# A change to a kernel

A Trainium2 kernel in Tile. Each change is traced through the code before it is run; then its result is given, and at the end why.

## The inputs

From the reference program:

~~~python
D_MODEL = 1024
BATCH = 1
SEQ = 2048
DEPTH = 1
DEC_BATCH = 1
DEC_SEQ = 64
PAST_LEN = 512
CHUNK = 64
D_PLE = 256
D_A = 1024
CONV_W = 3
H_B = 8
K_B = 128
V_B = 128
D_B = H_B * V_B
SPLIT_SIZES = (D_A, D_A, D_A, D_A, H_B * K_B, H_B * K_B, D_B, D_B, D_MODEL, D_MODEL)
N_IN = 4 * D_A + 2 * H_B * K_B + 2 * D_B + 2 * D_MODEL
EPS = 1e-6
QK_SCALE = K_B ** -0.5
kernel_name = 'hybrid_shortconv_hgrn2_stream_step'
_drawn_inputs = setup_inputs
def setup_inputs(seed: int = 0) -> dict:
    key = jax.random.key(seed)
    ks = jax.random.split(key, 20)
    nrm = jax.random.normal
    f32 = jnp.float32
    return {
        'x_prompt': nrm(ks[0], (BATCH, SEQ, D_MODEL), f32),
        'x_sample': nrm(ks[1], (DEC_BATCH, DEC_SEQ, D_MODEL), f32),
        'state_conv': nrm(ks[2], (DEPTH, DEC_BATCH, CONV_W - 1, D_A), f32),
        'state_hgrn': 0.5 * nrm(ks[3], (DEPTH, DEC_BATCH, H_B, K_B, V_B), f32),
        'p_prompt': nrm(ks[4], (DEPTH, BATCH, SEQ, D_PLE), f32),
        'p_sample': nrm(ks[5], (DEPTH, DEC_BATCH, DEC_SEQ, D_PLE), f32),
        'w_in': nrm(ks[6], (DEPTH, D_MODEL, N_IN), f32) * D_MODEL ** -0.5,
        'conv_w': nrm(ks[7], (DEPTH, CONV_W, D_A), f32) * CONV_W ** -0.5,
        'lb_raw': 0.1 * nrm(ks[8], (DEPTH + 1, H_B * K_B), f32),
        'g_pre': 1.0 + 0.05 * nrm(ks[9], (DEPTH, D_MODEL), f32),
        'g_onorm': 1.0 + 0.05 * nrm(ks[10], (DEPTH, D_B), f32),
        'w_a_out': nrm(ks[11], (DEPTH, D_A, D_MODEL), f32) * D_A ** -0.5,
        'w_b_out': nrm(ks[12], (DEPTH, D_B, D_MODEL), f32) * D_B ** -0.5,
        'w_o': nrm(ks[13], (DEPTH, D_MODEL, D_MODEL), f32) * D_MODEL ** -0.5,
        'g_post': 1.0 + 0.05 * nrm(ks[14], (DEPTH, D_MODEL), f32),
        'g_ple': 1.0 + 0.05 * nrm(ks[15], (DEPTH, D_MODEL), f32),
        'w_ple_gate': nrm(ks[16], (DEPTH, D_MODEL, D_MODEL), f32) * D_MODEL ** -0.5,
        'w_ple_proj': nrm(ks[17], (DEPTH, D_PLE, D_MODEL), f32) * D_PLE ** -0.5,
    }
def setup_inputs(seed=0):
    import zlib
    import numpy as np
    out = dict(_drawn_inputs(seed))
    spreads = {}
    factors = {'g_ple': 8.0}
    for name, (base, spread) in spreads.items():
        noise = np.random.default_rng([zlib.crc32(name.encode()), seed]).standard_normal(out[name].shape)
        drawn = base * np.exp(spread * noise) if base else spread * noise
        out[name] = __import__('jax').numpy.asarray(drawn.astype(out[name].dtype))
    for name, factor in factors.items():
        out[name] = (out[name] * factor).astype(out[name].dtype)
    return out
~~~

## The kernel

This version passes the check below. Lines that stand in the diff are not repeated here, as marked.

~~~python
# ... lines 1 to 4 stand in the diff
from concourse.masks import make_identity
from concourse._compat import with_exitstack
F32 = mybir.dt.float32
F32R = mybir.dt.float32r
I32 = mybir.dt.int32
AF = mybir.ActivationFunctionType
ALU = mybir.AluOpType
PSUM = bass.MemoryType.PSUM
P = 128
D = 1024
KB = D // P
NH = 8
CH = 64
SEQ = 2048
DEC = 64
TOK = SEQ + DEC
PLE = 256
EPS = 1e-6
QK_SCALE = 128 ** -0.5
VA, BA, CA, ZA, QQ, FF, IV, ZB, GA, GB = range(10)
W_A, W_B, W_O, W_G = 80, 88, 96, 104
# ... lines 26 to 53 stand in the diff
def hybrid_step(
    ctx: ExitStack,
    tc: tile.TileContext,
    x_tok: bass.AP,
    x_fm: bass.AP,
    p_fm: bass.AP,
    w_blk: bass.AP,
    w_ple: bass.AP,
    vecs: bass.AP,
    hist0: bass.AP,
    s0: bass.AP,
    y_fm: bass.AP,
    conv_p: bass.AP,
    conv_s: bass.AP,
    hgrn_p: bass.AP,
    hgrn_s: bass.AP,
):
# ... lines 71 to 83 stand in the diff
    uid = [0]
    def nm(s):
# ... lines 86 to 92 stand in the diff
    ident = const.tile([P, P], F32, tag="ident", name="ident")
    make_identity(nc, ident)
    ones = const.tile([P, 1], F32, tag="ones", name="ones")
    V.memset(ones, 1.0)
    mhalf = const.tile([P, 1], F32, tag="mhalf", name="mhalf")
    V.memset(mhalf, -0.5)
    caus = const.tile([P, P], I32, tag="caus", name="caus")
    tri = rt(P)
# ... lines 101 to 107 stand in the diff
    for i in range(2):
        t = const.tile([P, NT, P], F32, tag=f"att{i}", name=f"att{i}")
        V.memset(t, 0.0)
        atts.append(t)
    vec = const.tile([P, 9, KB], F32, tag="vec", name="vec")
    G.dma_start(vec, vecs)
    g_pre, g_on, g_post, g_ple = (vec[:, i, :] for i in range(4))
    cw = [vec[:, 4 + i, :] for i in range(3)]
    lb0, lb1 = vec[:, 7, :], vec[:, 8, :]
    lbt = const.tile([P, 4, KB], F32, tag="lbt", name="lbt")
    lb, omlb, nomlb = lbt[:, 0, :], lbt[:, 1, :], lbt[:, 2, :]
    tmp = lbt[:, 3, :]
    V.tensor_tensor(tmp, lb0, lb1, ALU.max)
    V.tensor_tensor(lb, lb0, tmp, ALU.subtract)
    V.tensor_tensor(omlb, lb1, tmp, ALU.subtract)
    A.activation(lb, lb, AF.Exp)
    A.activation(omlb, omlb, AF.Exp)
    V.tensor_tensor(tmp, lb, omlb, ALU.add)
    V.reciprocal(tmp, tmp)
    V.tensor_tensor(lb, lb, tmp, ALU.mult)
    V.tensor_scalar(omlb, lb, -1.0, 1.0, ALU.mult, ALU.add)
    V.tensor_scalar(nomlb, lb, 1.0, -1.0, ALU.mult, ALU.add)
    hist_p = const.tile([P, KB, 2], F32, tag="histp", name="hist_p")
# ... lines 131 to 137 stand in the diff
        else:
            V.tensor_copy(hi, src)
        (V if lo_eng == "dve" else G).tensor_tensor(lo, src, hi.bitcast(F32), ALU.subtract)
    def big_tile(slot):
        return big.tile([P, 2, KB, TB], F32R, tag=slot, name=nm(slot))
    def load_w(idx):
        parts = []
        for hf in range(2):
            raw = wp.tile([P, 4, P], F32, tag="raw", name=nm("raw"), bufs=3)
            SP.dma_start(raw, w_blk[idx, hf])
            hi = wp.tile([P, 4, P], F32R, tag="hi", name=nm("hi"))
            lo = wp.tile([P, 4, P], F32R, tag="lo", name=nm("lo"))
            with tc.high_priority():
# ... lines 151 to 157 stand in the diff
        hi, lo = w[k // 4]
        whi, wlo = hi[:, k % 4, :], lo[:, k % 4, :]
        T.matmul(ps, whi, act[:, 0, k, c], start=k == 0, stop=False)
        T.matmul(ps, whi, act[:, 1, k, c], start=False, stop=False)
        last[0] = T.matmul(ps, wlo, act[:, 0, k, c], start=False, stop=k == KB - 1).ins
    def gemm_ps(s):
        return psg.tile([P, 512], F32, tag="pg", name=nm("pg"))[:, : s["n"]]
    def cols_of(s):
        return slice(s["off"], s["off"] + s["n"])
    def gemm(idx, act, segs):
        w = load_w(idx)
        outs = []
        for s in segs:
            ps = gemm_ps(s)
# ... lines 172 to 177 stand in the diff
        pss = [gemm_ps(s) for _ in idxs]
        for ps, w in zip(pss, ws):
            for k in range(KB - 1):
                mm3(ps, w, act, k, cols_of(s))
        with placed():
            for ps, w in zip(pss, ws):
                mm3(ps, w, act, KB - 1, cols_of(s))
        return pss
    def tiles_of(n):
        return [(i, i * P, min(P, n - i * P)) for i in range((n + P - 1) // P)]
    def rstd_of(ms_ap, out_ap, scale):
        V.tensor_scalar(out_ap, ms_ap, scale, EPS, ALU.mult, ALU.add)
        shape = [out_ap.shape[0], out_ap.shape[1]]
        G.tensor_tensor(out_ap, out_ap, mhalf[: shape[0], :].to_broadcast(shape), ALU.pow)
    def spread(cols, n):
        pb = ps_attn()
        with placed():
            for i, o, ln in tiles_of(n):
                T.matmul(
                    pb[:, o : o + ln], cols[:ln, i : i + 1].to_broadcast([ln, P]), ident[:ln, :ln], start=True, stop=True
                )
        r = rt(n)
        A.copy(r, pb[:, :n])
        return r
    def col_rstd(acc, n):
        pc = ps_attn()
        cols = small.tile([P, NT], F32, tag="cols", name=nm("cols"))
        with placed():
            for i, o, ln in tiles_of(n):
                T.matmul(pc[:ln, i : i + 1], acc[:, o : o + ln], ones, start=True, stop=True)
        nf = n // P
        if nf:
            rstd_of(pc[:, :nf], cols[:, :nf], 1.0 / D)
# ... lines 211 to 216 stand in the diff
            cols = small.tile([P, NT], F32, tag="cols", name=nm("cols"))
# ... lines 218 to 224 stand in the diff
                rstd_of(sc[:ln, 0:1], cols[:ln, i : i + 1], 1.0 / D)
            s["cols"] = cols
        yield
        for s in segs:
            n = s["n"]
# ... lines 230 to 503 stand in the diff
            evac(1, pss[1:])
            j0 = 2
        else:
            j0 = 0
        for j in range(j0, KB):
# ... lines 509 to 526 stand in the diff
        rs = spread(cols, n)
        for j in range(KB):
            t = rt(n)
            V.scalar_tensor_tensor(t, xo[:, j, c], g_ple[:, j : j + 1], rs, ALU.mult, ALU.mult)
            split(t, h2[:, 0, j, c], h2[:, 1, j, c])
    def load_p(segs):
        ph = []
        for s in segs:
            n = s["n"]
            row = []
# ... lines 537 to 566 stand in the diff
            yield
    def run(gen, n=None):
        got = None
        for i, got in enumerate(gen):
            if n is not None and i + 1 == n:
                break
# ... lines 573 to 606 stand in the diff
                run(out, 1)
# ... lines 608 to 635 stand in the diff
    import numpy as np
    import concourse.bacc as bacc
    from concourse.bass_utils import run_bass_kernel_spmd
    i = {k: np.asarray(v) for k, v in inputs.items()}
# ... lines 640 to 647 stand in the diff
    vecs = np.stack(rows).reshape(9, KB, P).transpose(2, 0, 1)
    arrays = dict(
        x_tok=x,
        x_fm=x.T,
        p_fm=p.T,
        w_blk=w,
        w_ple=blocked(i["w_ple_proj"][0]),
        vecs=vecs,
        hist0=i["state_conv"][0, 0].reshape(2, KB, P).transpose(2, 1, 0),
        s0=i["state_hgrn"][0, 0],
    )
    arrays = {k: np.ascontiguousarray(v) for k, v in arrays.items()}
    outs = dict(y_fm=(D, TOK), conv_p=(P, KB, 2), conv_s=(P, KB, 2), hgrn_p=(NH, P, P), hgrn_s=(NH, P, P))
    nc = bacc.Bacc("TRN2", target_bir_lowering=False, num_devices=1)
    args = {k: nc.dram_tensor(k, a.shape, mybir.dt.from_np(a.dtype), kind="ExternalInput").ap() for k, a in arrays.items()}
    args |= {k: nc.dram_tensor(k, s, F32, kind="ExternalOutput").ap() for k, s in outs.items()}
    with tile.TileContext(nc) as tc:
        hybrid_step(tc, **args)
    r = run_bass_kernel_spmd(nc, [arrays], core_ids=[0]).results[0]
# ... lines 667 to 670 stand in the diff
~~~

## The check

Each version is built for the chip and then run in the instruction-level simulator with its race detector on. The run must end, and the outputs must be finite and agree with the reference within bounds. A version can fail by a data race, a semaphore race, a deadlock, NaN or inf, wrong values, a read of memory that it has not written, or a refusal by the build. The simulator fills memory that was never written with NaN and refuses most reads of bytes that still belong to an earlier tile. Tile gives a tile its slot at its first write; tiles of one tag take their slots in the order in which the code first writes them, while other ready work may be reordered; a deadlock over slots is found when the kernel is built. The race detector takes semaphore waits and drains, with what follows from them, as order. Queue order serves between TensorE's matmuls and transposes, except in the row-tile case below; on another engine it does not order a compute instruction's write after an earlier compute instruction's read, whatever the distance. It also counts as data races, when nothing orders them, two engines on one PSUM bank and 32-partition quadrant, reads included; two matmuls from different row tiles of one tiling mode into one bank and quadrant; and two Pool instructions in which different Q7 cores both read or both write the same 16 partitions, the cores being counted from each operand's start partition. A wait on an engine's compute instruction covers its earlier compute instructions. Most reads of SBUF or PSUM bytes last written under another tensor's name are refused, padding included.

## Change 1, to the kernel above

~~~diff
--- before.py
+++ after.py
@@ -1,4 +1,5 @@
 from contextlib import ExitStack, nullcontext
+from functools import partial
 import concourse.bass as bass
 import concourse.tile as tile
 from concourse import mybir
@@ -26,28 +27,29 @@
 LEAD = (1, 1, 5, 1)
 REST = 3
 PRE = 5
-TAIL = (1, 1, 3, 1)
-BLOCKS = [[512], [512], [512], [320, 256]]
+RING = 13
+XB = 3
+TAIL = (1, 1, 4, 1)
+TAIL2 = (1, 1, 3, 1)
+CUT = 512
+BLOCKS = [[288, 288], [512], [512], [512]]
 def plan():
     out, t0 = [], 0
     for sizes in BLOCKS:
-        segs, off = [], 0
-        for n in sizes:
-            g, runs, o = [], [], 0
-            n_p = max(0, min(n, SEQ - t0))
-            while o < n_p:
-                ln = min(2 * CH, n_p - o)
-                g.append(dict(off=o, len=ln, sample=False, first=t0 + o == 0))
-                o += ln
-            if n_p:
-                runs.append((0, n_p, False))
-            if n > n_p:
-                g.append(dict(off=n_p, len=n - n_p, sample=True, first=False))
-                runs.append((n_p, n - n_p, True))
-            segs.append(dict(t0=t0, off=off, n=n, groups=g, runs=runs, last=t0 <= SEQ - 1 < t0 + n))
-            t0 += n
-            off += n
-        out.append(segs)
+        n = sum(sizes)
+        segs = [dict(t0=t0 + sum(sizes[:i]), off=sum(sizes[:i]), n=w) for i, w in enumerate(sizes)]
+        runs, groups = [], []
+        for lo, hi, sample in ((0, CUT, False), (CUT, CUT + DEC, True), (CUT + DEC, TOK, False)):
+            a, b = max(lo, t0) - t0, min(hi, t0 + n) - t0
+            if a < b:
+                runs.append((a, b - a, sample))
+                for o in range(a, b, 2 * CH):
+                    groups.append(dict(off=o, len=min(2 * CH, b - o), sample=sample, first=t0 + o == 0))
+        npair = sum(g["len"] == 2 * CH for g in groups)
+        assert all(g["len"] == 2 * CH for g in groups[:npair])
+        parts = [groups[i : i + 4] for i in range(0, npair, 4)] + [[g] for g in groups[npair:]]
+        out.append(dict(t0=t0, n=n, segs=segs, runs=runs, npair=npair, parts=parts, groups=groups, last=t0 + n == TOK))
+        t0 += n
     assert t0 == TOK
     return out
 @with_exitstack
@@ -71,13 +73,12 @@
     nc = tc.nc
     V, A, G, T, SP = nc.vector, nc.scalar, nc.gpsimd, nc.tensor, nc.sync
     blocks = plan()
-    TB = max(sum(s["n"] for s in b) for b in blocks)
-    NS = max(s["n"] for b in blocks for s in b)
-    NT = (NS + P - 1) // P
+    TB = max(b["n"] for b in blocks)
+    NT = 4
     const = ctx.enter_context(tc.tile_pool(name="const", bufs=1))
     big = ctx.enter_context(tc.tile_pool(name="big", bufs=1))
     wp = ctx.enter_context(tc.tile_pool(name="wp", bufs=4))
-    ring = ctx.enter_context(tc.tile_pool(name="ring", bufs=18))
+    ring = ctx.enter_context(tc.tile_pool(name="ring", bufs=RING))
     small = ctx.enter_context(tc.tile_pool(name="small", bufs=4))
     psg = ctx.enter_context(tc.tile_pool(name="psg", bufs=5, space=PSUM))
     psa = ctx.enter_context(tc.tile_pool(name="psa", bufs=3, space=PSUM))
@@ -86,7 +87,7 @@
         uid[0] += 1
         return f"{s}_{uid[0]}"
     def rt(n=None):
-        t = ring.tile([P, NS + 4], F32, tag="r", name=nm("r"))
+        t = ring.tile([P, TB + 4], F32, tag="r", name=nm("r"))
         return t if n is None else t[:, :n]
     def ps_attn():
         return psa.tile([P, 512], F32, tag="pa", name=nm("pa"))
@@ -101,7 +102,7 @@
     G.memset(tri, 1.0)
     G.affine_select(out=tri, in_=tri, pattern=[[1, P]], compare_op=ALU.is_ge, fill=0.0, base=0, channel_multiplier=-1)
     V.tensor_copy(caus, tri)
-    keep = const.tile([P, NS], F32, tag="keep", name="keep")
+    keep = const.tile([P, TB], F32, tag="keep", name="keep")
     V.memset(keep, 1.0)
     V.memset(keep.rearrange("p (c t) -> p c t", t=CH)[:, :, 0:1], 0.0)
     atts = []
@@ -131,7 +132,7 @@
     V.memset(hist_p, 0.0)
     hist_s = const.tile([P, KB, 2], F32, tag="hists", name="hist_s")
     G.dma_start(hist_s, hist0)
-    state = const.tile([P, NH, P], F32, tag="state", name="state")
+    states = [None] * NH
     def split(src, hi, lo, hi_eng="act", lo_eng="dve"):
         if hi_eng == "act":
             A.copy(hi, src)
@@ -151,7 +152,7 @@
                 split(raw, hi, lo)
             parts.append((hi, lo))
         return parts
-    last = [None]
+    last, hooks = [None], []
     def placed():
         return tc.issue_after(last[0]) if last[0] is not None else nullcontext()
     def mm3(ps, w, act, k, c):
@@ -172,6 +173,8 @@
             for k in range(KB):
                 mm3(ps, w, act, k, cols_of(s))
             outs.append(ps)
+            if hooks:
+                hooks.pop(0)()
         return outs
     def gemm_late(idxs, act, s):
         ws = [load_w(i) for i in idxs]
@@ -211,6 +214,10 @@
         if n % P:
             rstd_of(pc[: n % P, nf : nf + 1], cols[: n % P, nf : nf + 1], 1.0 / D)
         return cols
+    def load_x(s, k):
+        t = ring.tile([P, 512], F32, tag="x", name=nm("x"), bufs=XB)[:, : s["n"]]
+        SP.dma_start(t, x_fm[k * P : (k + 1) * P, s["t0"] : s["t0"] + s["n"]])
+        return t
     def prenorm(segs, h):
         for s in segs:
             n = s["n"]
@@ -218,7 +225,7 @@
             for i, o, ln in tiles_of(n):
                 sc = small.tile([P, 2], F32, tag="ss2", name=nm("ss2"))
                 for hf in range(2):
-                    xt = wp.tile([P, 512], F32, tag="raw", name=nm("xt"), bufs=3)
+                    xt = rt(512)
                     SP.dma_start(xt[:ln], x_tok[s["t0"] + o : s["t0"] + o + ln, hf * 512 : hf * 512 + 512])
                     A.activation(xt[:ln], xt[:ln], AF.Square, accum_out=sc[:ln, hf : hf + 1])
                 V.tensor_tensor(sc[:ln, 0:1], sc[:ln, 0:1], sc[:ln, 1:2], ALU.add)
@@ -230,274 +237,229 @@
             rs = spread(s["cols"], n)
             c = slice(s["off"], s["off"] + n)
             for k in range(KB):
-                xk = rt(n)
-                SP.dma_start(xk, x_fm[k * P : (k + 1) * P, s["t0"] : s["t0"] + n])
+                xk = load_x(s, k)
                 V.scalar_tensor_tensor(xk, xk, g_pre[:, k : k + 1], rs, ALU.mult, ALU.mult)
                 split(xk, h[:, 0, k, c], h[:, 1, k, c])
                 yield
-    def path_a(segs, h, a, js):
-        for j in js:
-            p_c = gemm(CA * 8 + j, h, segs)
-            cs = []
-            for s, ps in zip(segs, p_c):
-                t = rt(s["n"])
-                A.copy(t, ps)
-                cs.append(t)
+    def path_a(bl, h, a):
+        segs, n = bl["segs"], bl["n"]
+        for j in range(KB):
+            ct = rt(n)
+            for s, ps in zip(segs, gemm(CA * 8 + j, h, segs)):
+                A.copy(ct[:, cols_of(s)], ps)
             yield
-            p_v = gemm(VA * 8 + j, h, segs)
-            cv = []
-            for s, ps, ct in zip(segs, p_v, cs):
-                u = rt()
-                pos = 0
-                conv = rt(s["n"])
-                for o, ln, smp in s["runs"]:
-                    hist = hist_s if smp else hist_p
-                    G.tensor_copy(u[:, pos : pos + 2], hist[:, j, :])
-                    V.tensor_tensor(u[:, pos + 2 : pos + 2 + ln], ps[:, o : o + ln], ct[:, o : o + ln], ALU.mult)
-                    G.tensor_copy(hist[:, j, :], u[:, pos + ln : pos + ln + 2])
-                    d = conv[:, o : o + ln]
-                    V.tensor_scalar(d, u[:, pos : pos + ln], cw[0][:, j : j + 1], None, ALU.mult)
-                    for w in (1, 2):
-                        V.scalar_tensor_tensor(d, u[:, pos + w : pos + w + ln], cw[w][:, j : j + 1], d, ALU.mult, ALU.add)
-                    pos += ln + 2
-                cv.append(conv)
+            u, conv = rt(), rt(n)
+            pos = [r[0] + 2 * i for i, r in enumerate(bl["runs"])]
+            hists = [hist_s if r[2] else hist_p for r in bl["runs"]]
+            for q, hist in zip(pos, hists):
+                G.tensor_copy(u[:, q : q + 2], hist[:, j, :])
+            for s, ps in zip(segs, gemm(VA * 8 + j, h, segs)):
+                for (o, ln, _), q in zip(bl["runs"], pos):
+                    lo, hi = max(o, s["off"]), min(o + ln, s["off"] + s["n"])
+                    if lo < hi:
+                        V.tensor_tensor(
+                            u[:, q + 2 + lo - o : q + 2 + hi - o], ps[:, lo - s["off"] : hi - s["off"]], ct[:, lo:hi], ALU.mult
+                        )
+            for (o, ln, _), q, hist in zip(bl["runs"], pos, hists):
+                d = conv[:, o : o + ln]
+                A.mul(d, u[:, q : q + ln], cw[0][:, j : j + 1])
+                for w in (1, 2):
+                    V.scalar_tensor_tensor(d, u[:, q + w : q + w + ln], cw[w][:, j : j + 1], d, ALU.mult, ALU.add)
+                G.tensor_copy(hist[:, j, :], u[:, q + ln : q + ln + 2])
             yield
-            p_z = gemm(ZA * 8 + j, h, segs)
-            zs = []
-            for s, ps in zip(segs, p_z):
-                t = rt(s["n"])
-                A.activation(t, ps, AF.Sigmoid)
-                V.tensor_tensor(t, ps, t, ALU.mult)
-                zs.append(t)
+            z = rt(n)
+            for s, ps in zip(segs, gemm(ZA * 8 + j, h, segs)):
+                A.activation(z[:, cols_of(s)], ps, AF.Sigmoid)
+                V.tensor_tensor(z[:, cols_of(s)], ps, z[:, cols_of(s)], ALU.mult)
             yield
-            p_b = gemm(BA * 8 + j, h, segs)
-            for s, ps, z, conv in zip(segs, p_b, zs, cv):
-                c = slice(s["off"], s["off"] + s["n"])
-                V.tensor_tensor(z, ps, z, ALU.mult)
-                V.tensor_tensor(conv, z, conv, ALU.mult)
-                split(conv, a[:, 0, j, c], a[:, 1, j, c])
+            for s, ps in zip(segs, gemm(BA * 8 + j, h, segs)):
+                V.tensor_tensor(z[:, cols_of(s)], ps, z[:, cols_of(s)], ALU.mult)
+            V.tensor_tensor(conv, z, conv, ALU.mult)
+            split(conv, a[:, 0, j, :n], a[:, 1, j, :n])
             yield
-    def gates(segs, h, idx):
-        sg = []
-        for s, ps in zip(segs, gemm(idx, h, segs)):
-            t = rt(s["n"])
+    def gates(bl, h, idx):
+        t = rt(bl["n"])
+        for s, ps in zip(bl["segs"], gemm(idx, h, bl["segs"])):
+            A.activation(t[:, cols_of(s)], ps, AF.Sigmoid)
+        return t
+    def chunks(t):
+        return t.rearrange("p (c t) -> p c t", t=CH)
+    def head_prep(bl, h, hd):
+        segs, n, npair = bl["segs"], bl["n"], bl["npair"]
+        nch, np1, np3 = n // CH, npair * P, npair * 3 * CH
+        sf, lg, b, eq = rt(n), rt(n), rt(n), rt(n)
+        for s, ps in zip(segs, gemm(FF * 8 + hd, h, segs)):
+            A.activation(sf[:, cols_of(s)], ps, AF.Sigmoid)
+        A.activation(lg, sf, AF.Ln, bias=lb[:, hd : hd + 1], scale=omlb[:, hd : hd + 1])
+        V.tensor_scalar(sf, sf, nomlb[:, hd : hd + 1], omlb[:, hd : hd + 1], ALU.mult, ALU.add)
+        V.tensor_tensor_scan(b, keep[:, :n], lg, 0.0, ALU.mult, ALU.add)
+        ref = chunks(b)[:, :, CH // 2 - 1 : CH // 2]
+        V.tensor_tensor(chunks(lg), chunks(b), ref.to_broadcast([P, nch, CH]), ALU.subtract)
+        qc = small.tile([P, 2, TB // CH], F32, tag="qc", name=nm("qc"))
+        f, r = qc[:, 0, :nch], qc[:, 1, :nch]
+        A.activation(r, ref.rearrange("p c o -> p (c o)"), AF.Exp)
+        A.activation(eq, lg, AF.Exp)
+        A.activation(lg, lg, AF.Exp, scale=-1.0)
+        V.tensor_tensor(f[:, 1:nch], r[:, 1:nch], chunks(eq)[:, : nch - 1, CH - 1], ALU.mult)
+        V.tensor_copy(f[:, 0:1], r[:, 0:1])
+        for g in bl["groups"]:
+            if g["sample"]:
+                c = g["off"] // CH
+                V.tensor_copy(f[:, c : c + 1], r[:, c : c + 1])
+        ke = ring.tile([P, TB // P * 3 * CH + CH], F32, tag="ke", name=nm("ke"), bufs=2)
+        ke4 = ke[:, :np3].rearrange("p (g c t) -> p g c t", c=3, t=CH)
+        f1, f2 = f[:, 0 : 2 * npair : 2], f[:, 1 : 2 * npair : 2]
+        def pairs(t):
+            return t[:, :np1].rearrange("p (g c t) -> p g c t", c=2, t=CH)
+        V.tensor_tensor(ke4[:, :, 0:3:2, :], pairs(sf), pairs(lg), ALU.mult)
+        V.tensor_tensor(ke4[:, :, 1, :], ke4[:, :, 0, :], f2.unsqueeze(2).to_broadcast([P, npair, CH]), ALU.mult)
+        V.tensor_tensor(f2, f2, f1, ALU.mult)
+        if n > np1:
+            V.tensor_tensor(ke[:, np3 : np3 + n - np1], sf[:, np1:n], lg[:, np1:n], ALU.mult)
+        yield
+        qe, qx = rt(n), rt(n)
+        for s, ps in zip(segs, gemm(QQ * 8 + hd, h, segs)):
+            t = qe[:, cols_of(s)]
             A.activation(t, ps, AF.Sigmoid)
-            sg.append(t)
-        return sg
-    def head_prep(segs, h, hd):
-        p_f = gemm(FF * 8 + hd, h, segs)
-        st = []
-        for s, ps in zip(segs, p_f):
-            n, nch = s["n"], s["n"] // CH
-            d = dict()
-            sf = rt(n)
-            A.activation(sf, ps, AF.Sigmoid)
-            lg = rt(n)
-            A.activation(lg, sf, AF.Ln, bias=lb[:, hd : hd + 1], scale=omlb[:, hd : hd + 1])
-            V.tensor_scalar(sf, sf, nomlb[:, hd : hd + 1], omlb[:, hd : hd + 1], ALU.mult, ALU.add)
-            b = rt(n)
-            V.tensor_tensor_scan(b, keep[:, :n], lg, 0.0, ALU.mult, ALU.add)
-            b3 = b.rearrange("p (c t) -> p c t", t=CH)
-            ref = b3[:, :, CH // 2 - 1 : CH // 2]
-            lg3 = lg.rearrange("p (c t) -> p c t", t=CH)
-            V.tensor_tensor(lg3, b3, ref.to_broadcast([P, nch, CH]), ALU.subtract)
-            qc = small.tile([P, 2, NS // CH], F32, tag="qc", name=nm("qc"))
-            r = qc[:, 1, :nch]
-            A.activation(r, ref.rearrange("p c o -> p (c o)"), AF.Exp)
-            eq = rt(n)
-            A.activation(eq, lg, AF.Exp)
-            A.activation(lg, lg, AF.Exp, scale=-1.0)
-            eq3 = eq.rearrange("p (c t) -> p c t", t=CH)
-            f = qc[:, 0, :nch]
-            if nch > 1:
-                V.tensor_tensor(f[:, 1:nch], r[:, 1:nch], eq3[:, : nch - 1, CH - 1], ALU.mult)
-            V.tensor_copy(f[:, 0:1], r[:, 0:1])
-            for g in s["groups"]:
-                if g["sample"] and g["off"]:
-                    c = g["off"] // CH
-                    V.tensor_copy(f[:, c : c + 1], r[:, c : c + 1])
-            npair = sum(g["len"] == P for g in s["groups"])
-            np3 = npair * 3 * CH
-            ke = ring.tile([P, NS // P * 3 * CH], F32, tag="ke", name=nm("ke"), bufs=2)
-            pr = slice(0, npair * P)
-            pair4 = lambda t: t[:, pr].rearrange("p (g c t) -> p g c t", c=2, t=CH)
-            ke4 = ke[:, :np3].rearrange("p (g c t) -> p g c t", c=3, t=CH)
-            if npair:
-                V.tensor_tensor(ke4[:, :, 0:3:2, :], pair4(sf), pair4(lg), ALU.mult)
-                f2 = f[:, 1 : 2 * npair : 2].unsqueeze(2)
-                V.tensor_tensor(ke4[:, :, 1, :], ke4[:, :, 0, :], f2.to_broadcast([P, npair, CH]), ALU.mult)
-                V.tensor_tensor(f[:, 1 : 2 * npair : 2], f[:, 1 : 2 * npair : 2], f[:, 0 : 2 * npair : 2], ALU.mult)
-            if n > npair * P:
-                V.tensor_tensor(ke[:, np3 : np3 + n - npair * P], sf[:, npair * P : n], lg[:, npair * P : n], ALU.mult)
-            d.update(eq=eq, eq3=eq3, f=f, ke=ke, np3=np3, npair=npair)
-            st.append(d)
-        yield st
-        p_q = gemm(QQ * 8 + hd, h, segs)
-        for s, ps, d in zip(segs, p_q, st):
-            n, nch = s["n"], s["n"] // CH
-            sq = rt(n)
-            A.activation(sq, ps, AF.Sigmoid)
-            V.scalar_tensor_tensor(sq, ps, QK_SCALE, sq, ALU.mult, ALU.mult)
-            V.tensor_tensor(sq, sq, d["eq"], ALU.mult)
-            qx = rt(n)
-            V.tensor_tensor(
-                qx.rearrange("p (c t) -> p c t", t=CH),
-                sq.rearrange("p (c t) -> p c t", t=CH),
-                d["f"].unsqueeze(2).to_broadcast([P, nch, CH]),
-                ALU.mult,
-            )
-            d.update(qe=sq, qx=qx)
-        yield
-        p_v = gemm(IV * 8 + hd, h, segs)
-        for s, ps, d in zip(segs, p_v, st):
-            vt = rt(s["n"])
-            A.copy(vt, ps)
-            d["vt"] = vt
-        yield
-        p_z = gemm(ZB * 8 + hd, h, segs)
-        zs = []
-        for s, ps in zip(segs, p_z):
-            t = rt(s["n"])
+            V.scalar_tensor_tensor(t, ps, QK_SCALE, t, ALU.mult, ALU.mult)
+        V.tensor_tensor(qe, qe, eq, ALU.mult)
+        V.tensor_tensor(chunks(qx), chunks(qe), f.unsqueeze(2).to_broadcast([P, nch, CH]), ALU.mult)
+        yield
+        vt = rt(n)
+        for s, ps in zip(segs, gemm(IV * 8 + hd, h, segs)):
+            A.copy(vt[:, cols_of(s)], ps)
+        yield
+        z = rt(n)
+        for s, ps in zip(segs, gemm(ZB * 8 + hd, h, segs)):
+            t = z[:, cols_of(s)]
             A.activation(t, ps, AF.Sigmoid)
             V.tensor_tensor(t, ps, t, ALU.mult)
-            zs.append(t)
-        yield zs
+        yield dict(eq=eq, f=f, ke=ke, np1=np1, np3=np3, qe=qe, qx=qx, vt=vt, z=z, last=bl["last"])
     cnt = [0]
     def cols3(t, nt):
         return t[:, : nt * P].rearrange("p (g c) -> p g c", c=P)
-    def head_attn(segs, hd, st):
-        outs = []
-        for s, d in zip(segs, st):
-            gs = s["groups"]
-            nt = len(gs)
-            npair = d["npair"]
-            ke, np3, qe, qx = d["ke"], d["np3"], d["qe"], d["qx"]
-            def ke_cols(i, g, part):
-                if g["len"] == P:
-                    b0 = i * 3 * CH
-                    return ke[:, b0 : b0 + CH] if part == 0 else ke[:, b0 + CH : b0 + 3 * CH]
-                b0 = np3 + g["off"] - npair * P
+    def head_attn(gs, d, hd, ob):
+        nt, ln = len(gs), gs[0]["len"]
+        o0, n = gs[0]["off"], nt * ln
+        ke, qe, z = d["ke"], d["qe"], d["z"]
+        def tile3():
+            if nt == 1:
+                return small.tile([P, 1, P], F32, tag="one", name=nm("one"))
+            return cols3(rt(), nt)
+        def ke_cols(g, both):
+            if ln == CH:
+                b0 = d["np3"] + g["off"] - d["np1"]
                 return ke[:, b0 : b0 + CH]
-            spans = []
-            if npair:
-                spans.append((slice(0, npair), P))
-            for i in range(npair, nt):
-                spans.append((slice(i, i + 1), CH))
-            p_k, p_v = ps_attn(), ps_attn()
+            b0 = g["off"] // P * 3 * CH
+            return ke[:, b0 + CH : b0 + 3 * CH] if both else ke[:, b0 : b0 + CH]
+        p_k, p_v = ps_attn(), ps_attn()
+        with placed():
             for i, g in enumerate(gs):
-                T.transpose(p_k[: g["len"], i * P : i * P + P], ke_cols(i, g, 1), ident)
-                T.transpose(p_v[: g["len"], i * P : i * P + P], d["vt"][:, g["off"] : g["off"] + g["len"]], ident)
-            kt, vt = cols3(rt(), nt), cols3(rt(), nt)
-            for sl, ln in spans:
-                A.copy(kt[:ln, sl, :], cols3(p_k, nt)[:ln, sl, :])
-                V.tensor_copy(vt[:ln, sl, :], cols3(p_v, nt)[:ln, sl, :])
-            p_a = ps_attn()
-            att = atts[cnt[0] % 2]
-            cnt[0] += 1
+                T.transpose(p_k[:ln, i * P : i * P + P], ke_cols(g, True), ident)
+            for i, g in enumerate(gs):
+                T.transpose(p_v[:ln, i * P : i * P + P], d["vt"][:, g["off"] : g["off"] + ln], ident)
+        kt, v = tile3(), tile3()
+        A.copy(kt[:ln], cols3(p_k, nt)[:ln])
+        A.copy(v[:ln], cols3(p_v, nt)[:ln])
+        p_a = ps_attn()
+        att = atts[cnt[0] % len(atts)]
+        cnt[0] += 1
+        with placed():
             for i, g in enumerate(gs):
                 o = g["off"]
-                T.matmul(p_a[:CH, i * P : i * P + CH], ke_cols(i, g, 0), qe[:, o : o + CH], start=True, stop=True)
-                if g["len"] == P:
-                    T.matmul(p_a[:, i * P + CH : i * P + P], ke_cols(i, g, 1), qe[:, o + CH : o + P], start=True, stop=True)
-            pa3 = cols3(p_a, nt)
-            for sl, ln in spans:
-                k = sl.stop - sl.start
-                V.copy_predicated(att[:CH, sl, :ln], caus[:CH, :ln].unsqueeze(1).to_broadcast([CH, k, ln]), pa3[:CH, sl, :ln])
+                T.matmul(p_a[:CH, i * P : i * P + CH], ke_cols(g, False), qe[:, o : o + CH], start=True, stop=True)
                 if ln == P:
-                    V.copy_predicated(
-                        att[CH:, sl, CH:], caus[CH:, CH:].unsqueeze(1).to_broadcast([CH, k, CH]), pa3[CH:, sl, CH:]
-                    )
-            p_u = ps_attn()
+                    T.matmul(p_a[:, i * P + CH : i * P + P], ke_cols(g, True), qe[:, o + CH : o + P], start=True, stop=True)
+        pa3 = cols3(p_a, nt)
+        V.copy_predicated(att[:CH, :nt, :ln], caus[:CH, :ln].unsqueeze(1).to_broadcast([CH, nt, ln]), pa3[:CH, :, :ln])
+        if ln == P:
+            V.copy_predicated(att[CH:, :nt, CH:], caus[CH:, CH:].unsqueeze(1).to_broadcast([CH, nt, CH]), pa3[CH:, :, CH:])
+        yield
+        p_u = ps_attn()
+        with placed():
+            for i in range(nt):
+                T.matmul(p_u[:, i * P : i * P + P], kt[:ln, i, :], v[:ln, i, :], start=True, stop=True)
+        ss = tile3()
+        prevs = []
+        sample = gs[0]["sample"]
+        if sample:
+            cur = small.tile([P, P], F32, tag="s0", name=nm("s0"), bufs=2)
+            G.dma_start(cur, s0[hd])
+        else:
+            cur = states[hd]
+        for i, g in enumerate(gs):
+            u = p_u[:, i * P : i * P + P]
+            c = (g["off"] + ln) // CH - 1
+            if g["first"]:
+                prevs.append(None)
+                V.tensor_copy(ss[:, i, :], u)
+            else:
+                prevs.append(cur)
+                V.scalar_tensor_tensor(ss[:, i, :], cur, d["f"][:, c : c + 1], u, ALU.mult, ALU.add)
+            cur = ss[:, i, :]
+        end = small.tile([P, P], F32, tag="state", name=nm("state"), bufs=NH + 2)
+        V.tensor_scalar(end, cur, d["eq"][:, c * CH + CH - 1 : c * CH + CH], None, ALU.mult)
+        if sample:
+            G.dma_start(hgrn_s[hd], end)
+        else:
+            states[hd] = end
+            if d["last"]:
+                G.dma_start(hgrn_p[hd], end)
+        yield
+        p_o = ps_attn()
+        with placed():
             for i, g in enumerate(gs):
-                ln = g["len"]
-                T.matmul(p_u[:, i * P : i * P + P], kt[:ln, i, :], vt[:ln, i, :], start=True, stop=True)
-            ss = cols3(rt(), nt)
-            prev = []
-            cur = state[:, hd, :]
-            for i, g in enumerate(gs):
-                u = p_u[:, i * P : i * P + P]
-                if g["sample"]:
-                    cur = small.tile([P, P], F32, tag="s0", name=nm("s0"), bufs=2)
-                    G.dma_start(cur, s0[hd])
-                prev.append(None if g["first"] else cur)
-                c = (g["off"] + g["len"]) // CH - 1
-                if g["first"]:
-                    V.tensor_copy(ss[:, i, :], u)
-                else:
-                    V.scalar_tensor_tensor(ss[:, i, :], cur, d["f"][:, c : c + 1], u, ALU.mult, ALU.add)
-                cur = ss[:, i, :]
-                end = i + 1 == nt or gs[i + 1]["sample"]
-                if g["sample"]:
-                    fin = small.tile([P, P], F32, tag="sf", name=nm("sf"), bufs=2)
-                    V.tensor_scalar(fin, cur, d["eq3"][:, c, CH - 1 : CH], None, ALU.mult)
-                    G.dma_start(hgrn_s[hd], fin)
-                elif end:
-                    d["fin"] = (cur, d["eq3"][:, c, CH - 1 : CH])
-            p_o = ps_attn()
-            for i, g in enumerate(gs):
-                ln, o = g["len"], g["off"]
+                o = g["off"]
                 dst = p_o[:ln, i * P : i * P + P]
-                T.matmul(dst, att[:ln, i, :ln], vt[:ln, i, :], start=True, stop=prev[i] is None)
-                if prev[i] is not None:
-                    T.matmul(dst, qx[:, o : o + ln], prev[i], start=False, stop=True)
-            if "fin" in d:
-                V.tensor_scalar(state[:, hd, :], d["fin"][0], d["fin"][1], None, ALU.mult)
-            if s["last"]:
-                G.dma_start(hgrn_p[hd], state[:, hd, :])
-            on = cols3(rt(), nt)
-            ms = small.tile([P, NT], F32, tag="cols", name=nm("ms"))
-            po3 = cols3(p_o, nt)
-            for sl, ln in spans:
-                k = sl.stop - sl.start
-                A.activation(on[:ln, sl, :], po3[:ln, sl, :], AF.Square)
-                V.tensor_reduce(ms[:ln, sl], on[:ln, sl, :], axis=mybir.AxisListType.X, op=ALU.add)
-                rstd_of(ms[:ln, sl], ms[:ln, sl], 1.0 / P)
-                V.tensor_tensor(on[:ln, sl, :], po3[:ln, sl, :], ms[:ln, sl].unsqueeze(2).to_broadcast([ln, k, P]), ALU.mult)
-            outs.append(on)
-        return outs
-    def head_out(segs, hd, ons, zs, ob):
-        for s, on, z in zip(segs, ons, zs):
-            n = s["n"]
-            p_t = ps_attn()
-            with placed():
-                for i, g in enumerate(s["groups"]):
-                    ln = g["len"]
-                    T.transpose(p_t[:, g["off"] : g["off"] + ln], on[:ln, i, :], ident[:ln, :ln])
-            V.scalar_tensor_tensor(z, p_t[:, :n], g_on[:, hd : hd + 1], z, ALU.mult, ALU.mult)
-            c = slice(s["off"], s["off"] + n)
-            split(z, ob[:, 0, hd, c], ob[:, 1, hd, c])
-    def path_b(segs, h, ob):
-        prev = None
+                T.matmul(dst, att[:ln, i, :ln], v[:ln, i, :], start=True, stop=prevs[i] is None)
+                if prevs[i] is not None:
+                    T.matmul(dst, d["qx"][:, o : o + ln], prevs[i], start=False, stop=True)
+        on = tile3()
+        ms = small.tile([P, NT], F32, tag="cols", name=nm("ms"))
+        po3 = cols3(p_o, nt)
+        A.activation(on[:ln], po3[:ln], AF.Square)
+        V.tensor_reduce(ms[:ln, :nt], on[:ln], axis=mybir.AxisListType.X, op=ALU.add)
+        rstd_of(ms[:ln, :nt], ms[:ln, :nt], 1.0 / P)
+        V.tensor_tensor(on[:ln], po3[:ln], ms[:ln, :nt].unsqueeze(2).to_broadcast([ln, nt, P]), ALU.mult)
+        yield
+        p_t = ps_attn()
+        with placed():
+            for i in range(nt):
+                T.transpose(p_t[:, i * ln : i * ln + ln], on[:ln, i, :], ident[:ln, :ln])
+        c = slice(o0, o0 + n)
+        V.scalar_tensor_tensor(z[:, c], p_t[:, :n], g_on[:, hd : hd + 1], z[:, c], ALU.mult, ALU.mult)
+        split(z[:, c], ob[:, 0, hd, c], ob[:, 1, hd, c])
+        yield
+    def path_b(bl, h, ob):
+        sg, d = [], None
+        def fills():
+            for j in range(4):
+                sg.append(gates(bl, h, GB * 8 + j))
+                yield
         for hd in range(NH + 1):
-            steps = head_prep(segs, h, hd) if hd < NH else iter(())
-            st = next(steps, None)
-            if hd == NH:
-                sg = [gates(segs, h, GB * 8)]
-            if prev:
-                ons = head_attn(segs, hd - 1, prev[0])
-            if hd == NH:
-                sg.append(gates(segs, h, GB * 8 + 1))
-            next(steps, None)
-            next(steps, None)
-            if prev:
-                head_out(segs, hd - 1, ons, prev[1], ob)
-            zs = next(steps, None)
-            prev = (st, zs)
-        sg.append(gates(segs, h, GB * 8 + 2))
+            if d:
+                attn = [head_attn(gs, d, hd - 1, ob) for gs in bl["parts"]]
+                hooks.extend(partial(next, g) for _ in range(4) for g in attn)
+            for d in head_prep(bl, h, hd) if hd < NH else fills():
+                pass
+            assert not hooks
         return sg
-    def sum_squares(j, src, acc, n):
+    def sum_squares(j, src, acc, n, eng):
         if j == 0:
             A.activation(acc, src, AF.Square)
         else:
             sq = rt(n)
             A.activation(sq, src, AF.Square)
-            V.tensor_tensor(acc, acc, sq, ALU.add)
-    def final_out(segs, mg, xo):
+            eng.tensor_tensor(acc, acc, sq, ALU.add)
+    def final_out(segs, mg, xo, end):
         accs = [rt(s["n"]) for s in segs]
         def evac(j, pss):
             for s, ps, acc in zip(segs, pss, accs):
-                V.tensor_copy(xo[:, j, cols_of(s)], ps)
-                sum_squares(j, ps, acc, s["n"])
+                if end:
+                    A.copy(xo[:, j, cols_of(s)], ps)
+                else:
+                    V.tensor_copy(xo[:, j, cols_of(s)], ps)
+                sum_squares(j, ps, acc, s["n"], V)
         if len(segs) == 1:
             pss = gemm_late([W_O, W_O + 1], mg, segs[0])
             evac(0, pss[:1])
@@ -509,18 +471,20 @@
             yield accs
             evac(j, gemm(W_O + j, mg, segs))
         yield accs
-    def final_norm(s, xo, acc, h2):
+    def final_norm(s, xo, acc, h2, eng):
         n, c = s["n"], cols_of(s)
         cols = col_rstd(acc, n)
+        xs = [load_x(s, j) for j in range(XB)]
         yield
         rs = spread(cols, n)
         acc2 = rt(n)
         for j in range(KB):
-            xk = rt(n)
-            SP.dma_start(xk, x_fm[j * P : (j + 1) * P, s["t0"] : s["t0"] + n])
+            if j + XB < KB:
+                xs.append(load_x(s, j + XB))
+            xk = xs[j]
             V.scalar_tensor_tensor(xo[:, j, c], xo[:, j, c], g_post[:, j : j + 1], rs, ALU.mult, ALU.mult)
             V.tensor_tensor(xo[:, j, c], xo[:, j, c], xk, ALU.add)
-            sum_squares(j, xo[:, j, c], acc2, n)
+            sum_squares(j, xo[:, j, c], acc2, n, eng)
         yield
         cols = col_rstd(acc2, n)
         yield
@@ -537,30 +501,33 @@
             for k in range(2):
                 raw = rt(n)
                 SP.dma_start(raw, p_fm[k * P : (k + 1) * P, s["t0"] : s["t0"] + n])
-                hi = ring.tile([P, NS + 4], F32R, tag="r", name=nm("phi"))[:, :n]
-                lo = ring.tile([P, NS + 4], F32R, tag="r", name=nm("plo"))[:, :n]
+                hi = ring.tile([P, TB + 4], F32R, tag="r", name=nm("phi"))[:, :n]
+                lo = ring.tile([P, TB + 4], F32R, tag="r", name=nm("plo"))[:, :n]
                 split(raw, hi, lo)
                 row.append((hi, lo))
             ph.append(row)
         return ph
-    def final_gate(segs, xo, h2, ph):
+    def ple(j, segs, ph):
+        raw = wp.tile([P, 4, P], F32, tag="raw", name=nm("raw"), bufs=3)[:, :2, :]
+        SP.dma_start(raw, w_ple[j])
+        whi = wp.tile([P, 4, P], F32R, tag="hi", name=nm("hi"))[:, :2, :]
+        wlo = wp.tile([P, 4, P], F32R, tag="lo", name=nm("lo"))[:, :2, :]
+        with tc.high_priority():
+            split(raw, whi, wlo)
+        for s, row in zip(segs, ph):
+            pp = gemm_ps(s)
+            for k, (hi, lo) in enumerate(row):
+                T.matmul(pp, whi[:, k, :], hi, start=k == 0, stop=False)
+                T.matmul(pp, whi[:, k, :], lo, start=False, stop=False)
+                last[0] = T.matmul(pp, wlo[:, k, :], hi, start=False, stop=k == 1).ins
+            yield pp
+    def final_gate(segs, xo, h2, pps):
         for j in range(KB):
             p_g = gemm(W_G + j, h2, segs)
-            raw = wp.tile([P, 4, P], F32, tag="raw", name=nm("raw"), bufs=3)[:, :2, :]
-            SP.dma_start(raw, w_ple[j])
-            whi = wp.tile([P, 4, P], F32R, tag="hi", name=nm("hi"))[:, :2, :]
-            wlo = wp.tile([P, 4, P], F32R, tag="lo", name=nm("lo"))[:, :2, :]
-            split(raw, whi, wlo)
-            for s, ps, row in zip(segs, p_g, ph):
-                n = s["n"]
-                c = slice(s["off"], s["off"] + n)
+            for s, ps, pp in zip(segs, p_g, pps(j)):
+                n, c = s["n"], cols_of(s)
                 t = rt(n)
                 A.activation(t, ps, AF.Sigmoid)
-                pp = psg.tile([P, 512], F32, tag="pg", name=nm("pg"))[:, :n]
-                for k, (hi, lo) in enumerate(row):
-                    T.matmul(pp, whi[:, k, :], hi, start=k == 0, stop=False)
-                    T.matmul(pp, whi[:, k, :], lo, start=False, stop=False)
-                    T.matmul(pp, wlo[:, k, :], hi, start=False, stop=k == 1)
                 V.tensor_tensor(t, pp, t, ALU.mult)
                 V.tensor_tensor(t, t, xo[:, j, c], ALU.add)
                 SP.dma_start(y_fm[j * P : (j + 1) * P, s["t0"] : s["t0"] + n], t)
@@ -573,34 +540,34 @@
         return got
     slots = ["X", "Y"]
     h = big_tile(slots[0])
-    run(prenorm(blocks[0], h))
+    run(prenorm(blocks[0]["segs"], h))
     a = big_tile("Z")
-    lead = path_a(blocks[0], h, a, range(KB))
-    for bi, segs in enumerate(blocks):
+    lead = path_a(blocks[0], h, a)
+    for bi, bl in enumerate(blocks):
+        segs, n = bl["segs"], bl["n"]
         run(lead)
         m = big.tile([P, KB, TB], F32, tag="M", name=nm("m"))
         for j in range(KB):
-            sg = gates(segs, h, GA * 8 + j)
-            for s, t, ps in zip(segs, sg, gemm(W_A + j, a, segs)):
-                V.tensor_tensor(m[:, j, cols_of(s)], ps, t, ALU.mult)
+            sg = gates(bl, h, GA * 8 + j)
+            for s, ps in zip(segs, gemm(W_A + j, a, segs)):
+                V.tensor_tensor(m[:, j, cols_of(s)], ps, sg[:, cols_of(s)], ALU.mult)
         ob = big_tile(slots[1])
-        sgs = path_b(segs, h, ob)
+        sgs = path_b(bl, h, ob)
         mg = big_tile("Z")
         for j in range(KB):
-            sg = sgs[j] if j < len(sgs) else gates(segs, h, GB * 8 + j)
-            for s, t, ps in zip(segs, sg, gemm(W_B + j, ob, segs)):
-                c = cols_of(s)
-                V.tensor_tensor(t, ps, t, ALU.mult)
-                V.tensor_tensor(t, t, m[:, j, c], ALU.add)
-                split(t, mg[:, 0, j, c], mg[:, 1, j, c])
+            sg = sgs[j] if j < len(sgs) else gates(bl, h, GB * 8 + j)
+            for s, ps in zip(segs, gemm(W_B + j, ob, segs)):
+                V.tensor_tensor(sg[:, cols_of(s)], ps, sg[:, cols_of(s)], ALU.mult)
+            V.tensor_tensor(sg, sg, m[:, j, :n], ALU.add)
+            split(sg, mg[:, 0, j, :n], mg[:, 1, j, :n])
         xo = big.tile([P, KB, TB], F32, tag="M", name=nm("xo"))
         h2 = big_tile(slots[0])
         slots.reverse()
-        if bi + 1 < len(blocks):
+        if not bl["last"]:
             h = big_tile(slots[0])
-            pre = prenorm(blocks[bi + 1], h)
+            pre = prenorm(blocks[bi + 1]["segs"], h)
             run(pre, 1)
-            out = final_out(segs, mg, xo)
+            out = final_out(segs, mg, xo, False)
             accs = run(out, 1)
             for _ in range(PRE):
                 run(pre, 2)
@@ -608,28 +575,39 @@
             run(pre)
             run(out)
             a = big_tile("Z")
-            lead = path_a(blocks[bi + 1], h, a, range(KB))
-            norms = [final_norm(s, xo, acc, h2) for s, acc in zip(segs, accs)]
+            lead = path_a(blocks[bi + 1], h, a)
+            norms = [final_norm(s, xo, acc, h2, V) for s, acc in zip(segs, accs)]
             ph = load_p(segs)
             for n in LEAD:
                 run(lead, n)
                 for g in norms:
                     run(g, 1)
             run(lead, REST)
-            run(final_gate(segs, xo, h2, ph))
+            run(final_gate(segs, xo, h2, partial(ple, segs=segs, ph=ph)))
         else:
-            s0, s1 = segs
-            acc0 = run(final_out([s0], mg, xo))[0]
-            out1 = final_out([s1], mg, xo)
-            acc1 = run(out1, 1)[0]
-            gate0, gate1 = (final_gate([s], xo, h2, load_p([s])) for s in segs)
-            for fill, s, acc in ((out1, s0, acc0), (gate0, s1, acc1)):
-                g = final_norm(s, xo, acc, h2)
-                for n in TAIL:
-                    run(fill, n)
-                    run(g, 1)
-                run(fill)
-            run(gate1)
+            (s,) = segs
+            acc = run(final_out(segs, mg, xo, True))[0]
+            half = s["n"] // 2
+            hs = [dict(t0=s["t0"] + o, off=s["off"] + o, n=half) for o in (0, half)]
+            norms = [final_norm(q, xo, acc[:, q["off"] : q["off"] + half], h2, G) for q in hs]
+            pp = big.tile([P, KB, TB], F32, tag=slots[0], name=nm("pp"))
+            ph = load_p(segs)
+            def ple_all():
+                for j in range(KB):
+                    for ps in ple(j, segs, ph):
+                        A.copy(pp[:, j, : s["n"]], ps)
+                    yield
+            fill = ple_all()
+            for i, n in enumerate(TAIL):
+                run(fill, n)
+                run(norms[0], 1)
+            run(fill)
+            gate = [final_gate([q], xo, h2, lambda j, q=q: [pp[:, j, cols_of(q)]]) for q in hs]
+            for n in TAIL2:
+                run(gate[0], n)
+                run(norms[1], 1)
+            run(gate[0])
+            run(gate[1])
     G.dma_start(conv_p, hist_p)
     G.dma_start(conv_s, hist_s)
 def kernel(**inputs):
@@ -640,8 +618,10 @@
     def blocked(w):
         k, n = w.shape
         return w.reshape(k // P, P, n // P, P).transpose(2, 1, 0, 3)
-    x = np.concatenate([i["x_prompt"][0], i["x_sample"][0]], 0)
-    p = np.concatenate([i["p_prompt"][0, 0], i["p_sample"][0, 0]], 0)
+    def tokens(prompt, sample):
+        return np.concatenate([prompt[:CUT], sample, prompt[CUT:]], 0)
+    x = tokens(i["x_prompt"][0], i["x_sample"][0])
+    p = tokens(i["p_prompt"][0, 0], i["p_sample"][0, 0])
     w = np.concatenate([blocked(i[k][0]) for k in ("w_in", "w_a_out", "w_b_out", "w_o", "w_ple_gate")], 0)
     w = w.reshape(-1, P, 2, 4, P).transpose(0, 2, 1, 3, 4)
     rows = [i[k][0] for k in ("g_pre", "g_onorm", "g_post", "g_ple")] + list(i["conv_w"][0]) + list(i["lb_raw"])
@@ -667,4 +647,5 @@
     y = np.ascontiguousarray(r["y_fm"].T)
     conv = [np.ascontiguousarray(r[k].transpose(2, 1, 0)).reshape(1, 1, 2, D) for k in ("conv_p", "conv_s")]
     st = [r[k].reshape(1, 1, NH, P, P) for k in ("hgrn_p", "hgrn_s")]
-    return y[:SEQ].reshape(1, SEQ, D), y[SEQ:].reshape(1, DEC, D), conv[0], st[0], conv[1], st[1]
+    xp = np.concatenate([y[:CUT], y[CUT + DEC :]], 0).reshape(1, SEQ, D)
+    return xp, y[CUT : CUT + DEC].reshape(1, DEC, D), conv[0], st[0], conv[1], st[1]
~~~

### Trace

1. The hunks, in order.
- Import of `partial`.
- `plan`: blocks 288+288, 512, 512, 512. The sample tokens move to 512..575. `runs` and `groups` move from the segments to the block, and `parts` is new.
- `TB` stays 576, `NT = 4`, and tag "r" of pool `ring` has 13 slots.
- `rt` and `keep` widen to `TB`.
- `state` becomes the list `states`, tag "state", 10 slots.
- `hooks` is popped once per segment in `gemm`.
- New `load_x`: tag "x", `bufs=XB` = 3.
- `prenorm`: `xt` moves to tag "r", `xk` to tag "x".
- `path_a`, `gates`, `head_prep` work on whole blocks. `ke` grows by 64 columns.
- `head_attn` becomes a four-stage generator, with tags "one", "r", "s0", "state", "cols", "pa".
- `path_b` fills `hooks`.
- `sum_squares` and `final_out` choose an engine.
- `final_norm` loads three x tiles ahead.
- `ple` is split out of `final_gate`.
- Main loop: the last block is cut into halves, with `pp` in a big slot.
- Host: tokens are reordered in and out.

2. `plan` by hand. Block 0 has t0 = 0, n = 576, runs (0,512,prompt) and (512,64,sample). Its groups sit at 0, 128, 256, 384 with length 128 and at 512 with length 64. So npair = 4 and there are two parts. Blocks 1 to 3 start at 576, 1088 and 1600, each with one run of 512, four pairs and one part. 1600 + 512 = 2112 = `TOK`, and both asserts hold.

3. Does `assert not hooks` hold? Block 0 queues 4 × 2 = 8 hooks, and `head_prep` runs four gemms of two segments, 8 pops. Later blocks queue 4 and pop 4. `fills` also runs four gemms. `head_attn` has four `yield`s, so no `next` runs off the end.

4. Bounds in block 0.
- `u` has 580 columns and `pos` = [0, 514]. The last access `u[:, q + ln : q + ln + 2]` is 578:580.
- Segment 1 (288..575) writes `u` 290:514 from `ps` 0:224, and 516:580 from `ps` 224:288. With the history copies at 0:2 and 514:516 and segment 0 at 2:290, every column is written.
- `ke` has 4 × 192 + 64 = 832 columns, and the sample write is 768:832.
- `qc` has 9 chunks. The sample has c = 8 and reads `eq[:, 575:576]`.
- `keep` is 576 = 9 × 64 wide.
All of these land inside their tiles.

5. Space, bytes per partition.
- Ring before: 18 × 2064 + 2 × 3072 = 43296. After: 13 × 2320 + 3 × 2048 + 2 × 3328 = 42960.
- `state` (4096) and "sf" (1024) go. "state" (5120) and "one" (2048) come, and `keep` gains 256.
- The net growth is about 2 KiB before padding.
The allocator's limit is not printed, so a refusal for space is not established here.

6. Slots in `path_b`.
- "state": block 0 holds eight prompt tiles until block 1. Each sample tile is freed by `G.dma_start(hgrn_s[hd], end)`. Nine live tiles fit in ten slots.
- `states[hd]` is None only in block 0, where group 0 has `first` and never reads `cur`.
- "one": `kt`, `v`, `ss`, `on` are four tiles for four slots, all read before the next head.
- "pa": each stage reads out its own banks, at most three.
- "r": the old head holds `eq, qe, qx, vt, z`, the hook adds `kt, v`, and the new head adds `sf, lg, b, eq`. That is 11 of 13. `vt`, `b`, `sf`, `lg` and `kt` are free before `ss, qe, qx` arrive.
No cycle forms in this part.

7. Tag "x" inside one `final_norm`. `xs = [load_x(s, j) for j in range(XB)]` fills all three slots. At j = 0, `xs.append(load_x(s, j + XB))` asks for a fourth. It gets the slot of x0 once `V.tensor_tensor(xo[:, j, c], xo[:, j, c], xk, ALU.add)` has read it, and that read needs only `rs` and x0. At j = 4 the load of x7 follows the read of x4, and j = 5..7 load nothing. A single norm therefore drains. This covers blocks 1 and 2, which have one segment. It also covers the last block, where the `TAIL` loop takes `norms[0]` through all four stages before `norms[1]` starts.

8. Tag "x" with two norms, block 0. `norms` has two generators, A and B, stepped by `for n in LEAD: run(lead, n); for g in norms: run(g, 1)`.
- Trip 1 runs stage 1 of A, then stage 1 of B. The code writes A.x0, A.x1, A.x2, B.x0, B.x1, B.x2.
- Trip 2 runs stage 2 of A, writing A.x3 to A.x7, then stage 2 of B.
- Tiles of one tag are first written in code order, so B.x0..x2 take their slots before A.x3.
- A's trips j = 0, 1, 2 free the three slots, and B.x0..x2 fill them.
- A.x3 now needs the release of one of B's tiles.
Can B's reads run ahead of the rest of A's stage 2?

9. B's add of `xk` reads `xo[:, j, c]` after `V.scalar_tensor_tensor(xo[:, j, c], xo[:, j, c], g_post[:, j : j + 1], rs, ...)`, so it needs B's `rs`. That tile comes from `r = rt(n)` and `A.copy(r, pb[:, :n])` in `spread`, tag "r". In code order the "r" writes of trip 2 are A.rs, A.acc2, A's `sq` for j = 1..7 (`sq = rt(n)`, `A.activation(sq, src, AF.Square)`), and only then B.rs. A's `sq` at j = 3 reads `xo[:, 3, c]` after the add of A.x3. The chain is:
- A.x3 waits for a slot held by B.x0..x2.
- Each of those waits for B.rs.
- B.rs waits, by tag order, for A.sq(3).
- A.sq(3) waits for A.x3.
Free "r" slots do not help, because the order binds and not the count. No other tile holds an "x" slot that could be freed, since `run(pre)` has already finished. The cycle is closed.

10. Remaining places.
- `G.tensor_tensor(acc, acc, sq, ALU.add)` has only SBUF operands, which the Trainium skill's PSUM page requires of GpSimd.
- `pp` takes the slot of `ob` after `slots.reverse()`. It is written for all eight j (7 by `TAIL`, 1 by `run(fill)`) before `gate[0]` reads it.
- `att[CH:, :, :CH]` keeps its memset zeros under the same name.
- The halves read `acc` at 0:256 and 256:512, both written.
- The closure name `s0` is no longer rebound.
- Whether `A.mul` accepts a `[128,1]` multiplier is decided in builder code that is left out.

11. Weighing. The slot cycle of steps 8 and 9 depends on no timing. It follows from three "x" slots, two interleaved norms in block 0 and the write order within each tag, and such a deadlock is found when the kernel is built, before any race or value is tested. A refusal for space or for an operand would come no later, but it is only possible and the printed lines do not show it. The forecast is a deadlock over the "x" slots in the tail of block 0.

Verdict before the run: it deadlocks (chance of passing: 7 in 100).

### Result

The version deadlocked.

~~~text
DeadlockException: Deadlock detected!
Tile x_1292_8412 (needed by I-8413, InstDMACopy from kernel.py::219) is waiting for a slot of tag 'x' of pool 'ring' (bufs=3); all of that tag's slots are held by x_1277_8354, x_1278_8356, x_1279_8358.
Tile pg_1369_8750 (needed by I-8751, InstMatmult from kernel.py::161) is waiting for a slot of tag 'pg' of pool 'psg' (bufs=5); all of that tag's slots are held by pg_1326_8528, pg_1333_8567, pg_1341_8609, pg_1350_8650, pg_1358_8693.
Tile hi_1401_8899 (needed by I-8901, InstTensorCopy from kernel.py::138) is waiting for a slot of tag 'hi' of pool 'wp' (bufs=4); all of that tag's slots are held by hi_1364_8740, hi_1367_8746, hi_1392_8858, hi_1395_8864.
Tile raw_1411_8946 (needed by I-8947, InstDMACopy from kernel.py::148) is waiting for a slot of tag 'raw' of pool 'wp' (bufs=3); all of that tag's slots are held by raw_1400_8897, raw_1403_8903, raw_1408_8940.
If the tiles on a line above must be live at the same time, raise bufs= for their tag or give some of them another tag.
  line 644, in kernel: with tile.TileContext(nc) as tc:
~~~

## Trying a fix

Steps 8 and 9 found it: `x_1292_8412` is A.x3, and the holders `x_1277_8354`, `x_1278_8356`, `x_1279_8358` are B.x0 to B.x2, of tag 'x' (bufs=3). A repair must write them after A's eight loads; moving the prefetch past the `yield` needs no extra space.

~~~diff
--- before.py
+++ after.py
@@ -475,6 +475,6 @@
         n, c = s["n"], cols_of(s)
         cols = col_rstd(acc, n)
+        yield
         xs = [load_x(s, j) for j in range(XB)]
-        yield
         rs = spread(cols, n)
         acc2 = rt(n)
~~~

All eight x tiles of A now precede those of B, and each needs only a read that A itself makes, so three slots suffice. Space is unchanged. In block 0 tag "r" peaks at 13 of 13: eight `phi`/`plo` tiles, `conv`, A's `acc2`, and B's `rs`, `acc2`, `sq`; each `sq` frees itself, so it drains. The 'pg', 'hi' and 'raw' waits look like consequences. Races and values, hidden until now, remain the risk. Chance of passing: 86 in 100.

The patched version passed the check.

The run confirms the order of tag "x" and that no race or wrong value lay behind it; it was not run on a chip. The patch cures the fault for the check, and each norm gives up its first three loads before the `yield`, also where one norm runs alone. "A repair must write them after" is too strong: six "x" slots, with still three loads ahead, would break the cycle too, if their 6144 more bytes per partition fit. "each needs only a read that A itself makes" fails for A.x0 to A.x2, whose slots `prenorm` frees.

## Why change 1 failed

The deciding rule comes from the check's description: tiles of one tag are first written in code order. It ties two tags together here, because the tiles that hold the "x" slots are released only by readers whose `rs` stands in the "r" order behind work that waits for "x".

The earlier kernel took `xk = rt(n)` after `rs`, inside the loop, and held no x tile across a `yield`. It also never stepped two norms in turn: each of its first three blocks has one segment, and its last block runs its two norms one after the other. The change brought in both the early loads and, with the block 288+288, the alternation.

On a chip. The build stops while the instructions are being ordered, so no program exists and nothing reaches a chip.

The trace in hindsight. Steps 8 and 9 decided it, by the right cause. The message lists no wait for an "r" slot, which fits step 9's claim that order binds and not count. Step 9's list of the "r" writes of trip 2 is incomplete: `run(lead, n)` first writes `u` and `conv`, which come before A.rs and leave the chain as it is.

Step 5 left space open on an unprinted limit, and step 10 left `A.mul` open on left-out builder code. The patched version keeps every tile size and slot count of the change and its `A.mul`, and it passed, so both were harmless. The trace named no second fault, and the run of the patched version showed none.

To carry over. When a change loads tiles ahead across a `yield` and several such generators alternate, list each tag's first writes in code order. Then check that the readers which free the held slots need no tile, of whatever tag, whose first write stands behind work that waits for those slots.
